# A change to a kernel

A Trainium2 kernel in raw Bass. Each change is traced through the code before it is run; then its result is given, and at the end why.

## The inputs

From the reference program:

~~~python
D_MODEL = 1024
BATCH = 1
SEQ = 256
DEPTH = 2
CHUNK = 64
GDN_HEADS = 8
GDN_DK = 128
GDN_DV = 128
GDN_CONV = 4
GDN_QK = GDN_HEADS * GDN_DK
GDN_V = GDN_HEADS * GDN_DV
GDN_IN = 2 * GDN_QK + 2 * GDN_V + 2 * GDN_HEADS
GDN_DT_MIN = 1e-3
GDN_DT_MAX = 1e-1
S5_GROUP = 16
S5_GROUPS = D_MODEL // S5_GROUP
S5_STATE = 64
S5_DT_MIN = 1e-3
S5_DT_MAX = 1e-1
D_FF = 11 * D_MODEL // 4
N_EXPERTS = 8
TOP_K = 2
D_FF_EXPERT = D_FF // 2
N_EVEN = (DEPTH + 1) // 2
N_ODD = DEPTH // 2
ALPHA = (2 * DEPTH) ** 0.25
BETA_INIT = (8 * DEPTH) ** -0.25
LN_EPS = 1e-5
NORM_EPS = 1e-6
DEPTH_2 = 1
PLE_DIM = 256
CONV_WIDTH = D_MODEL // 2
CONV_HEADS = 8
CONV_K = 3
SGU_WIDTH = D_MODEL // 2
SGU_HEADS = 8
SGU_HEAD_DIM = SGU_WIDTH // SGU_HEADS
CHUNK_2 = 128
MIX_WIDTH = CONV_WIDTH + SGU_WIDTH
IN_PROJ_WIDTH = 3 * CONV_WIDTH + 2 * SGU_WIDTH
N_GROUPS = 4
EXPERTS_PER_GROUP = 8
TOP_K_INNER = 2
D_EXPERT = D_MODEL // 2
EPS = 1e-6
_drawn_inputs = setup_inputs
def setup_inputs(seed=0):
    out = dict(first_inputs(seed))
    for name, value in second_inputs(seed + 1).items():
        if name != "x":
            out[name + "_2"] = value
    return out
def setup_inputs(seed=0):
    import zlib
    import numpy as np
    out = dict(_drawn_inputs(seed))
    spreads = {}
    factors = {'gdn_norm_g': 2.873,
     's5_lam_re': 8.0,
     's5_b_re': 3.083,
     's5_c_re': 3.142,
     'moe_b_router': 8.0,
     'g_sgu_2': 3.185,
     'b_group_2': 6.615,
     'b_router_2': 3.582,
     'g_ple_2': 7.891}
    for name, (base, spread) in spreads.items():
        noise = np.random.default_rng([zlib.crc32(name.encode()), seed]).standard_normal(out[name].shape)
        drawn = base * np.exp(spread * noise) if base else spread * noise
        out[name] = jnp.asarray(drawn.astype(out[name].dtype))
    for name, factor in factors.items():
        out[name] = (out[name] * factor).astype(out[name].dtype)
    return out
~~~

## The kernel

This version passes the check below. Parts that the changes do not touch are left out, as marked.

~~~python
from contextlib import ExitStack
from typing import NamedTuple
import numpy as np
import concourse.bass as bass
from concourse import mybir
F32 = mybir.dt.float32
F32R = mybir.dt.float32r
I32 = mybir.dt.int32
U32 = mybir.dt.uint32
ALU = mybir.AluOpType
ACT = mybir.ActivationFunctionType
AX = mybir.AxisListType
P = 128
SEQ, D = 256, 1024
HALVES, DC = SEQ // P, D // P
# ... lines 16 to 20 left out
S5_GROUPS, S5_STATE, S5_CH = 64, 64, 16
PAIRS = S5_GROUPS // 2
STEP = 4
NSTEP = SEQ // STEP
# ... lines 25 to 34 left out
UNIT = 4096
# ... lines 36 to 45 left out
        self.sem, self.n = sem, 0
# ... lines 47 to 50 left out
def program(nc, I, out, upto="all"):
    ctx = ExitStack()
    with ctx:
# ... lines 54 to 56 left out
        def sem(name):
            if name not in sems:
                sems[name] = ctx.enter_context(nc.semaphore(name))
            return sems[name]
# ... lines 61 to 100 left out
        g_t, beta, sp_t, sp_a = (cs(HALVES, HEADS) for _ in range(4))
        rn = cs(HALVES, 2 * HEADS)
        gc, eg, kd_s, kb_s, kbg_s, rq_s = (cs(HALVES, HEADS) for _ in range(6))
# ... lines 104 to 114 left out
        WORK, FFN_R_AT, K0_AT, SPLIT_AT, SPLIT = 30208, 20480, 26944, 9664, 4 * D + 4 * UNIT
        GX_AT = QKV * (2 * SEQ + TAPS - 1) + 2 * D
        GW_AT = GX_AT + D
        with nc.sbuf_tensor("sb_ring", [P, RING, UNIT], F32) as ring, \
                nc.sbuf_tensor("sb_xT", [P, DC, SEQ], F32) as xT, \
                nc.sbuf_tensor("sb_lnp", [P, 2, D], F32) as lnp, \
                nc.sbuf_tensor("sb_work", [P, WORK], F32) as work:
# ... lines 122 to 125 left out
        with nc.sbuf_tensor("sb_below_gw", [P, GW_AT], F32), \
                nc.sbuf_tensor("sb_gw_r", [P, 3, 2 * D], F32R) as gw_r:
# ... lines 128 to 157 left out
        sb("below_end", [P, WORK - SPLIT_AT - SPLIT])
        with nc.sbuf_tensor("sb_spare", [P, UNIT], F32) as spare:
            pass
        s5_in_high = sb("s5_in_high", [P, 4, D], F32R)
        def bc(ap, axis, n):
            a = ap.unsqueeze(axis)
# ... lines 164 to 176 left out
        dve_link = Chain(sem("dve_link"))
        NLOADS = 11
        def phase(n):
            return 4 * (1 + BARRIERS.index(n))
# ... lines 181 to 217 left out
            act.activation(dn_buffer(p), dn_piece(ring, p), ACT.Copy).then_inc(sem("dense_high"), 1)
        def dn_low(v, p):
            v.wait_ge(sem("dense_high"), p + 1)
# ... lines 221 to 260 left out
        def row_moments(v, n, h, ins):
# ... lines 262 to 266 left out
            v.reciprocal(rtmp[:, h, :], rtmp[:, h, :]).then_inc(sem("var_inv"), 1)
        def rows_at(n):
            return 4 * ROWS_WRITTEN.index(n)
# ... lines 270 to 318 left out
        def turn_evacuate(eng, n, gain, dst=None):
            for h in range(HALVES):
                turn_half_evacuate(eng, n, gain, dst, h)
        def turn_half_evacuate(eng, n, gain, dst, h):
            t = TSTAGE[n]
            for q in range(2):
                eng.wait_ge(sem("turned"), 4 * t + 2 * h + q + 1)
                o = (xT if dst is None else dst)[:, 4 * q:4 * q + 4, h * P:(h + 1) * P]
# ... lines 327 to 332 left out
        cw = Carver(work, 0, WORK)
# ... lines 334 to 343 left out
        S = cw(HEADS, P)
        c2 = Carver(work, 0, QKV * (SEQ + TAPS - 1))
# ... lines 346 to 365 left out
        def bank_own(b, part=0):
            return bank[b][:, HD * CHUNK * part:HD * CHUNK * (part + 1)].rearrange("p (i c) -> p i c", i=HD)
# ... lines 368 to 378 left out
        def gd_high(act, s):
# ... lines 380 to 386 left out
            elif r >= QKV:
                j, i = divmod(r - QKV, 4)
# ... lines 389 to 445 left out
        def awake(n, b):
            for _ in range(n):
                mm(bank[b][:, 0:P], ident, ident)
        def gdn_tensor(pe):
            for c in range(QKV):
# ... lines 451 to 461 left out
                if c in SUMS_AT:
                    head_sums(pe, SUMS_AT.index(c))
# ... lines 464 to 488 left out
            for c, t in enumerate((first64, last64)):
                ins = mm(bank[3][:, 64 + 16 * c:80 + 16 * c], t, g_all)
            ins.then_inc(sem("gates_ps"), 1)
            for G in range(NGRP):
# ... lines 493 to 506 left out
                for i in range(HD):
                    for c, r in enumerate(CH):
                        kk = kT[:, h0 + i, h * P + CHUNK * c:h * P + CHUNK * (c + 1)]
                        mm(bank_own(4 + G % 2)[r, i, :], kk, kk)
                for i in range(HD):
                    for c, r in enumerate(CH):
# ... lines 513 to 563 left out
            for G in range(NGRP):
# ... lines 565 to 573 left out
                for i in range(HD):
                    j = HD * G + i
                    for c, r in enumerate(CH):
# ... lines 577 to 646 left out
        def gdn_scalar(act):
# ... lines 648 to 690 left out
            def rows_scaled(G):
                h, h0 = G // 2, HD * (G % 2)
                act.wait_ge(sem("krows_ps"), G + 1)
                for dst, by in ((kd, kd_s), (kbg, kbg_s)):
                    for i in range(HD):
                        act.activation(dst[:, HD * G + i, :], bank[0][:, i * P:(i + 1) * P], ACT.Copy, scale=by[:, h, h0 + i:h0 + i + 1])
# ... lines 697 to 748 left out
        def gdn_vector(v):
# ... lines 750 to 779 left out
            v.reciprocal(rn[:, :, :], rn[:, :, :]).then_inc(sem("gates_vector"), 1)
            v.wait_ge(sem("gates_act"), 1)
            dve_link(v, v.tensor_scalar(beta[:, :, :], beta[:, :, :], 1.0, None, ALU.add))
            dve_link(v, v.reciprocal(beta[:, :, :], beta[:, :, :]))
# ... lines 784 to 858 left out
            def inverted(h):
# ... lines 860 to 865 left out
                v.reciprocal(o, m).then_inc(sem("oms_inv"), 1)
# ... lines 867 to 940 left out
                    norm_stats(v, 0, xres, h, j, ins)
                norm_half(v, 0, xres, xres, h)
            x_low(1)
        def gdn_gpsimd(g):
            g.memset(pick_one[:, 0:31], 0.0).then_inc(sem("zg_done"), 1)
            g.memset(pick_one[:, 31:32], 1.0).then_inc(sem("zg_done"), 1)
            g.memset(pick_one[:, 32:63], 0.0).then_inc(sem("zg_done"), 1)
            g.wait_ge(sem("small_loaded"), 16 * NLOADS)
            for h in range(HALVES):
                g.wait_ge(sem("z_done"), 4 + h + 1)
                z_h = zs[:, h, :].rearrange("p (e d) -> p e d", e=HEADS)
                g.tensor_tensor(z_h, z_h, bc(norm_g, 1, HEADS), ALU.mult).then_inc(sem("zg_done"), 1)
        def load_norm(eng, n):
            eng.dma_start(lnp[:, 0, :], I["ln_rows"][n, 0]).then_inc(sem("lnp_loaded"), 16)
            eng.dma_start(lnp[:, 1, :], I["ln_rows"][n, 1]).then_inc(sem("lnp_loaded"), 16)
        fw = Carver(work, 0, WORK)
        bt = fw(DC, 2 * STEP, P)
        y_at = fw.at
        y_re, y_im = ([None] * STEP for _ in range(2))
        for j in range(STEP):
            y_re[j], y_im[j] = fw(PAIRS, 32), fw(PAIRS, 32)
        s5_phase_at = fw.at
        cosT = fw(PAIRS, NSTEP)
        sinT = fw(PAIRS, NSTEP)
        assert fw.at == FFN_R_AT
        uT = fw(DC, SEQ)
        s5_hid = fw(DC, SEQ)
        rot_r, rot_i, pw_r, pw_i, decay4, pw_sq = (fw(PAIRS) for _ in range(6))
        s5_tmp_at = fw.at
        NP2 = DC * S5_STATE + PAIRS
# ... lines 971 to 985 stand in the diff
        ff_high = [lnp_r[:, 0, :], lnp_r[:, 1, :], k0_r[:, :]]
        ff_silu = [s5_hid[:, 6 + i, :] for i in range(2)]
        FF_ORDER = []
        for b, nch in enumerate(FF_BLOCKS * 2):
            for c in range(nch):
                FF_ORDER += [("g", b, c), ("u", b, c)] + ([("d", b, c - 2)] if c >= 2 else [])
            FF_ORDER += [("d", b, nch - 2), ("d", b, nch - 1)]
        FF_PIECES = len(FF_ORDER)
        NCH = 2 * sum(FF_BLOCKS)
        TWO_PI = 2 * np.pi
        C1 = float(np.float32(6.28125))
        C2 = float(np.float32(TWO_PI - C1))
        C2 = float(np.frombuffer((np.frombuffer(np.float32(C2).tobytes(), np.uint32) & 0xFFFFF000).tobytes(), np.float32)[0])
        C3 = float(np.float32(TWO_PI - C1 - C2))
        MAGIC = 1.5 * 2.0 ** 23
        PI_LO = float(np.nextafter(np.float32(np.pi), np.float32(0)))
        LOADS_S5 = 9
        def ff_unit(s):
            kind, b, c = FF_ORDER[s]
            return U_FFN + 3 * b + "gud".index(kind)
        def ff_piece(tile, s):
            kind, b, c = FF_ORDER[s]
            nch = FF_BLOCKS[b % 3]
            w = tile[:, ff_unit(s) % RING, 0:D * nch]
            if kind == "d":
                return w[:, D * c:D * (c + 1)]
            return w.rearrange("p (k n) -> p k n", k=DC)[:, :, c * P:(c + 1) * P]
        FF_LAST = FF_PIECES - 2
        def ff_buffer(s):
# ... lines 1015 to 1018 left out
        def ffn_tensor(pe):
            for s, (kind, b, c) in enumerate(FF_ORDER[:FF_LAST]):
# ... lines 1021 to 1046 left out
                    f = NCH - FF_PIECES + s
                    if h == 0:
                        pe.wait_ge(sem("ffn_split"), s + 1)
                        pe.wait_ge(sem("ffn_hid"), f + 1)
                    wh_, wl_, hh, hl = ff_buffer(s), ff_piece(ring_r, s), ff_hh[:, f % 3, :], ff_hl[:, f % 3, :]
                    for j in range(2):
                        n = slice(512 * j, 512 * j + 512)
                        o = bank[2 * h + j][:, :]
                        mm(o, hh[:, t], wh_[:, n], False, False)
                        mm(o, hl[:, t], wh_[:, n], False, False)
                        ins = mm(o, hh[:, t], wl_[:, n], False, f == NCH - 1)
                ins.then_inc(sem("ffn_used"), 1)
        def ffn_scalar(act):
            for s in range(FF_PIECES + 5):
                if s < FF_PIECES:
                    unit_ready(act, ff_unit(s))
                    if s >= 3:
                        act.wait_ge(sem("ffn_used"), s - 2)
                    act.activation(ff_buffer(s), ff_piece(ring, s), ACT.Copy).then_inc(sem("ffn_high"), 1)
                if 0 <= s - 3 < FF_PIECES and FF_ORDER[s - 3][0] == "g":
                    kind, b, c = FF_ORDER[s - 3]
                    f = ff_chunk(b, c)
                    act.wait_ge(sem("ffn_used"), s - 1)
                    if f >= 2:
                        act.wait_ge(sem("ffn_hid"), f - 1)
                    act.activation(ff_silu[f % 2], bank[4 + c][:, 0:SEQ], ACT.Silu).then_inc(sem("ffn_silu"), 1)
                if 0 <= s - 4 < FF_PIECES and FF_ORDER[s - 4][0] == "g":
                    kind, b, c = FF_ORDER[s - 4]
                    f = ff_chunk(b, c)
                    act.wait_ge(sem("ffn_mul"), f + 1)
# ... lines 1077 to 1097 stand in the diff
            assert FF_PIECES % 3 == 0
            for p in range(3):
                dn_high(act, D_S5IN + p)
            norm_scalar(act, 1)
            turn_evacuate(act, 1, None, xT_r)
        def ff_bc(f):
            b = 0
            while f >= FF_BLOCKS[b % 3]:
                f -= FF_BLOCKS[b % 3]
                b += 1
            return b, f
        def ffn_vector(v):
            for s in range(FF_PIECES + 5):
                if 0 <= s - 4 < FF_PIECES and FF_ORDER[s - 4][0] == "g":
                    kind, b, c = FF_ORDER[s - 4]
                    f = ff_chunk(b, c)
                    v.wait_ge(sem("ffn_silu"), f + 1)
                    v.tensor_tensor(ff_silu[f % 2], ff_silu[f % 2], bank[4 + c][:, SEQ:], ALU.mult).then_inc(sem("ffn_mul"), 1)
                if s < FF_PIECES:
                    v.wait_ge(sem("ffn_high"), s + 1)
                    v.tensor_tensor(ff_piece(ring_r, s), ff_piece(ring, s), ff_buffer(s).bitcast(F32), ALU.subtract)\
                     .then_inc(sem("ffn_split"), 1)
                if 0 <= s - 4 < FF_PIECES and FF_ORDER[s - 4][0] == "g":
                    f = ff_chunk(*FF_ORDER[s - 4][1:])
                    v.wait_ge(sem("ffn_hh"), f + 1)
                    v.tensor_tensor(ff_hl[:, f % 3, :], ff_silu[f % 2], ff_hh[:, f % 3, :].bitcast(F32), ALU.subtract)\
                     .then_inc(sem("ffn_hid"), 1)
                s5_prepare(v, s)
            for p in range(2):
                dn_low(v, D_S5IN + p)
            for h in range(HALVES):
                v.wait_ge(sem("ffn_used"), FF_LAST + h + 1)
                for j in range(2):
                    xs = xres[:, h, 512 * j:512 * j + 512]
                    ins = v.scalar_tensor_tensor(xs, xs, ALPHA, bank[2 * h + j][:, :], ALU.mult, ALU.add)
                    norm_stats(v, 1, xres, h, j, ins)
            norm_vector(v, 1, xres, xres)
            for h in range(HALVES):
                for q in range(2):
                    o = (slice(None), slice(4 * q, 4 * q + 4), slice(h * P, (h + 1) * P))
                    v.wait_ge(sem("xT_ready"), 4 + 2 * h + q + 1)
                    v.tensor_tensor(s5_x_low[o], bank3(2 * h + q), xT_r[o].bitcast(F32), ALU.subtract)\
                     .then_inc(sem("xl_ready"), 1)
            dn_low(v, D_S5IN + 2)
        def half_product(v, o, a_1, b_1, a_2, b_2, tmp, op):
            v.tensor_tensor(o, a_1, b_1, ALU.mult)
            dve_link(v, v.tensor_tensor(tmp, a_2, b_2, ALU.mult))
            dve_link(v, v.tensor_tensor(o, o, tmp, op))
        def s5_prepare(v, s):
            st = slice(DC * S5_STATE, NP2)
            l2 = slice(0, DC * S5_STATE)
            def rows2(t):
# ... lines 1150 to 1188 stand in the diff
                dve_link(v, v.tensor_tensor(rot_i, rot_r, rot_i, ALU.mult))
# ... lines 1190 to 1239 stand in the diff
                    if j == 1:
                        v.wait_ge(sem("s5_masked"), 16)
                    v.tensor_tensor(n_r, p_r, st1(ar), ALU.mult)
                if part == 1:
                    dve_link(v, v.tensor_tensor(tmp, p_i, st1(ai), ALU.mult))
                if part == 2:
                    dve_link(v, v.tensor_tensor(n_r, n_r, tmp, ALU.add))
                if part == 3:
                    v.tensor_tensor(n_i, p_i, st1(ar), ALU.mult)
                if part == 4:
                    dve_link(v, v.tensor_tensor(tmp, p_r, st1(ai), ALU.mult))
                if part == 5:
                    dve_link(v, v.tensor_tensor(n_i, n_i, tmp, ALU.subtract))
            def square():
                dve_link(v, v.tensor_tensor(pw_sq, pw_i, pw_i, ALU.mult))
                dve_link(v, v.tensor_tensor(pw_i, pw_r, pw_i, ALU.mult))
                dve_link(v, v.tensor_tensor(pw_i, pw_i, pw_i, ALU.add))
                dve_link(v, v.tensor_tensor(pw_r, pw_r, pw_r, ALU.mult))
                dve_link(v, v.tensor_tensor(pw_r, pw_r, pw_sq, ALU.subtract))
            def turn(m, lo, hi, part, first=0, n=PAIRS):
                i, a, o = slice(first, first + n), slice(lo, hi), slice(m + lo, m + hi)
                tmp = work[:, s5_tmp_at:s5_tmp_at + n * (hi - lo)].rearrange("p (a m) -> p a m", a=n)
                p_r, p_i = bc(pw_r[:, i], 2, hi - lo), bc(pw_i[:, i], 2, hi - lo)
                if part == 0:
# ... lines 1264 to 1283 stand in the diff
        rotb = [ft(8, PQ, NSTEP) for _ in range(2)]
        k_own = [ft(D).rearrange("p (z c) -> p z c", z=DC)] + [lnp[:, i, :].rearrange("p (z c) -> p z c", z=DC) for i in range(2)]
        d_diag = spare[:, 3 * D:4 * D].rearrange("p (z c) -> p z c", z=DC)
        dec_rows = [early[:, i:i + PQ, :].rearrange("p a (b t) -> p (a b) t", t=NSTEP) for i in (0, 10)]
        GLU_AT = 26112
        glu_s = work[:, GLU_AT:GLU_AT + D].rearrange("p (h n) -> p h n", h=HALVES)
        glu_t = work[:, GLU_AT + D:GLU_AT + D + 512]
        sums_T = work[:, SPLIT_AT:SPLIT_AT + DC * SEQ].rearrange("p (k t) -> p k t", k=DC)
        centred = work[:, XN_AT:XN_AT + 2 * D].rearrange("p (h d) -> p h d", h=HALVES)
        def s5_in():
            return psum[:, 2:2 + PQ, 0:2 * NSTEP].rearrange("p i (r t) -> p i r t", r=2)
        y_all = work[:, y_at:y_at + STEP * 2 * D].rearrange("p (n r a c) -> p n r a c", n=STEP, r=2, a=PAIRS)
# ... lines 1296 to 1302 stand in the diff
            ins.then_inc(sem("k0_ps"), 1)
        def s5_tensor(pe):
            def projected(c):
                if c >= 2:
                    pe.wait_ge(sem("s5_u_done"), c - 1)
                dn_columns_tensor(pe, D_S5IN + c, bank[c % 2][:, 0:SEQ], xT_r, s5_x_low)
            def driven(q):
                pe.wait_ge(sem("s5_u_done"), q + 1)
                if q >= 1:
                    pe.wait_ge(sem("s5_pre"), q)
                for ri in range(2):
                    for s in range(STEP):
                        for i in range(PQ):
                            r = slice(32 * i, 32 * i + 32)
                            ins = mm(s5_in()[:, i, ri, :],
                                     bt[r, q, 2 * s + ri, :], uT[r, q, s::STEP], s == 0, s == STEP - 1)
                ins.then_inc(sem("s5_in_ps"), 1)
            def read_out(z):
                if z == 0:
                    pe.wait_ge(sem("k0_done"), PQ * (STEP - 1))
                    pe.wait_ge(sem("s5_pool"), 5)
                if z >= 2:
                    pe.wait_ge(sem("s5_gelu"), 2 * (z - 1))
                yb = bank[6 + z % 2][:, 0:SEQ].rearrange("p (n s) -> p n s", s=STEP)
                u = uT[:, z, :].rearrange("p (n s) -> p n s", s=STEP)
                mm(yb[:, :, STEP - 1], d_diag[:, z, :], u[:, :, STEP - 1], True, False, skip_group_check=True)
                for n in range(STEP - 1):
                    mm(yb[:, :, n:STEP - 1], k_own[n][:, z, :], u[:, :, 0:STEP - 1 - n], False, False, skip_group_check=True)
                pe.wait_ge(sem("s5_post"), z + 1)
                for part, y in enumerate((y_re, y_im)):
                    hh = rotb[z % 2][:, 4 + part, :, :]
                    for i in range(PQ):
                        mm(yb[32 * i:32 * i + 32, :, STEP - 1], y[0][:, PQ * z + i, :], hh[:, i, :], False, part == 1,
                           skip_group_check=True)
                    for n in range(STEP - 1):
                        for i in range(PQ):
                            ins = mm(yb[32 * i:32 * i + 32, 1:, n], y[n + 1][:, PQ * z + i, :], hh[:, i, 0:NSTEP - 1], False, part == 1,
# ... lines 1340 to 1401 left out
        def s5_scalar(act):
# ... lines 1403 to 1414 left out
            for c in range(DC):
# ... lines 1416 to 1420 left out
                if c >= 3 and c - 3 < STEP - 1:
# ... lines 1422 to 1476 left out
        def s5_vector(v):
            def turning(t, q):
                return bc(t[:, PQ * q:PQ * (q + 1), :], 1, 2)
            def turned_in(q):
# ... lines 1481 to 1485 left out
                v.tensor_tensor(B[:, 0:2], drive, turning(cosT, q), ALU.mult)
                v.tensor_tensor(B[:, 2:4], drive, turning(sinT, q), ALU.mult).then_inc(sem("s5_pre"), 1)
# ... lines 1488 to 1499 left out
            def turned_out(z):
# ... lines 1501 to 1504 left out
                v.tensor_tensor(B[:, 4:6], B[:, 2:4], turning(cosT, z), ALU.mult)
                v.tensor_tensor(B[:, 6:8], B[:, 2:4], turning(sinT, z), ALU.mult).then_inc(sem("s5_out"), 1)
# ... lines 1507 to 1578 left out
        ew = Carver(work, 0, WORK)
# ... lines 1580 to 1584 left out
        e_silu = [ew(512) for _ in range(2)]
# ... lines 1586 to 1621 left out
        def pick_vector(v, src):
            top_vector(v, src)
            shape = [P, 2, HALVES, 8]
            dve_link(v, v.tensor_tensor(oh[:, :, :, :], iota[:, 0:8].unsqueeze(1).unsqueeze(1).to_broadcast(shape),
                                        topi[:, :, 0:2].rearrange("p h i -> p i h").unsqueeze(3).to_broadcast(shape), ALU.is_equal))
            v.tensor_tensor(gw[:, :, 0:1], top[:, :, 1:2], top[:, :, 0:1], ALU.subtract).then_inc(sem("top_diff"), 1)
        def weights_vector(v, n, wmul):
            v.wait_ge(sem("top_exp"), n + 1)
            dve_link(v, v.tensor_scalar(gw[:, :, 2:3], gw[:, :, 1:2], 1.0, None, ALU.add))
            dve_link(v, v.reciprocal(gw[:, :, 2:3], gw[:, :, 2:3]))
# ... lines 1632 to 1649 left out
        wh = [sw(HALF) for _ in range(SPLITS)]
        wl = [sw(HALF) for _ in range(SPLITS)]
# ... lines 1652 to 1655 left out
        def m1_pe_names(e):
# ... lines 1657 to 1661 left out
            return (["g0a", "g0b"] + (["c0", "c1", "c2", "c3"] if even and e > 0 else [])
                    + ["u0a", "u0b", "g1a", "g1b", "t0", "u1a", "u1b", "d0a", "d0b", "g2a", "g2b", "t1"]
                    + (["st"] if even else []) + ["u2a", "u2b"] + (["gs"] if even else [])
                    + (["x0", "x1", "x2"] if more else []) + ["d1a", "t2", "d1b"] + (["x3"] if more else []) + ["d2a", "d2b"])
        def m1_act_names(e):
# ... lines 1667 to 1671 left out
            return ((["y0", "y1"] if e > 0 else []) + ["s0", "th0", "s1", "th1", "s2"] + (["st", "gs"] if even else [])
# ... lines 1673 to 1701 left out
        def split_high(act, e, i):
            if i % 2 == 0:
                unit_ready(act, U_MOE1 + UNITS_EXPERT * e + i // 2)
            if NH * e + i >= SPLITS:
                be, bi = divmod(NH * e + i - SPLITS, NH)
# ... lines 1707 to 1715 left out
        def moe1_tensor(pe):
# ... lines 1717 to 1741 left out
            def up(e, name, o):
                n = FF_BLOCKS[int(name[1])] * P
                slots = slice(P * (e % 2), P * (e % 2) + P)
                for ab in range(2):
                    i = 2 * M1_STREAM.index(name) + ab
# ... lines 1747 to 1752 left out
            def turn(e, b, o):
                pe.wait_ge(dved, M1_DVE[e, f"h{b}"])
                for c in range(FF_BLOCKS[b]):
                    ins = pe.transpose(o[:, c * P:(c + 1) * P], e_hid[:, c * P:(c + 1) * P], ident)
                ins.then_inc(step, 1)
            def down(e, b, ab):
                i = 2 * M1_STREAM.index(f"d{b}") + ab
# ... lines 1760 to 1767 left out
            def down_last():
                i = 2 * M1_STREAM.index("d2")
# ... lines 1770 to 1793 left out
            for e in range(EXPERTS):
# ... lines 1795 to 1806 left out
                if not even:
                    pe.wait_ge(actd, M1_ACT[e - 1, "st"])
                elif e > 0:
                    pe.wait_ge(dved, M1_DVE[e, "c3"])
                turn(e, 0, bank[6])
# ... lines 1812 to 1816 left out
                turn(e, 1, bank[7])
# ... lines 1818 to 1838 left out
                turn(e, 2, bank[7])
# ... lines 1840 to 1849 left out
        def moe1_scalar(act):
# ... lines 1851 to 1887 left out
            for e in range(EXPERTS):
# ... lines 1889 to 1902 left out
                if even:
                    act.wait_ge(ped, M1_PE[e, "st"])
# ... lines 1905 to 2060 left out
        def home2(n):
            i = n % HOMES2
            if i < 3:
                return work[:, EXTRA_AT + UNIT * i:EXTRA_AT + UNIT * (i + 1)]
            if i == 3:
                return spare[:, :]
# ... lines 2067 to 2070 left out
            return work[:, SPLIT_AT + UNIT * (i - 4):SPLIT_AT + UNIT * (i - 3)]
        assert SPLIT_AT + 2 * UNIT <= EXTRA_AT and EXTRA_AT + 3 * UNIT <= WORK
        def m2_pe_names(g):
# ... lines 2074 to 2078 left out
            return (["k0", "k1"] + (["c0", "c1", "c2", "c3"] if g > 0 else []) + [f"k{i}" for i in range(2, DC)]
                    + (["st", "gs"] if even else []) + (["x0", "x1", "x2", "x3"] if more else []) + ["t", "d0", "d1", "d2", "d3"])
        def m2_act_names(g):
# ... lines 2082 to 2086 left out
            return ((["y0", "y1"] if g > 0 else []) + ["s"] + (["st", "gs"] if even else [])
# ... lines 2088 to 2106 left out
        def moe2_tensor(pe):
# ... lines 2108 to 2150 left out
            def turn(g):
                pe.wait_ge(dved, M2_DVE[g, "h"])
                for c in range(4):
                    ins = pe.transpose(bank[2][:, c * P:(c + 1) * P], e_hid[:, c * P:(c + 1) * P], ident)
                ins.then_inc(step, 1)
                pe.wait_ge(dved, M2_DVE[g, "t"])
# ... lines 2157 to 2162 left out
            for g in range(PACKS):
# ... lines 2164 to 2196 left out
                if more:
                    pe.wait_ge(dved, M2_DVE[g, "s1"])
                    pe.wait_ge(actd, M2_ACT[g - 1, "st"])
# ... lines 2200 to 2205 left out
                turn(g)
# ... lines 2207 to 2214 left out
            with pe.If(flag == 1):
                turn(LAST_PACK)
# ... lines 2217 to 2219 left out
            with pe.Else():
                turn(LAST_PACK)
                down_last()
                combine(LAST_PACK)
        def moe2_scalar(act):
# ... lines 2225 to 2256 left out
            for g in range(PACKS):
# ... lines 2258 to 2264 left out
                if even:
                    act.wait_ge(ped, M2_PE[g, "st"])
# ... lines 2267 to 2273 left out
        def moe2_vector(v):
# ... lines 2275 to 2289 left out
            in_group = ohG[:, :, :].unsqueeze(3).to_broadcast(by_group)
# ... lines 2291 to 2296 left out
            v.tensor_tensor(mask2[:, :, :].rearrange("p h (g e) -> p h g e", g=GROUPS2),
                            topi[:, :, :].unsqueeze(2).to_broadcast(by_group), in_group, ALU.mult).then_inc(sem("mask_ready"), 1)
# ... lines 2299 to 2308 left out
            def selected(pair):
                for h in range(HALVES):
                    o = sel_pair[:, h, :].rearrange("p (o e s) -> p o e s", o=2, e=PACK)
                    shape = [P, 2, PACK, SLOTS2]
                    v.tensor_tensor(o, iota[:, 0:SLOTS2].unsqueeze(1).unsqueeze(1).to_broadcast(shape),
                                    rank2[:, 2 * pair:2 * pair + 2, h, :].unsqueeze(3).to_broadcast(shape), ALU.is_equal).then_inc(step, 1)
# ... lines 2315 to 2328 left out
            dve_link(v, v.reciprocal(gw[:, :, 5:6], gw[:, :, 5:6]))
# ... lines 2330 to 2333 left out
            dve_link(v, v.tensor_tensor(own_logits, top[:, :, :].unsqueeze(2).to_broadcast(by_group), in_group, ALU.mult))
# ... lines 2335 to 2396 left out
        def overflow_body_tensor(pe, n):
            nb, x = len(OVER_BLOCKS[n]), OVER_X[n]
            step = sem(f"over_step{n}")
            with pe.Fori(0, OVER_EXPERTS[n]) as it:
                over_wait(pe, n, it, 1)
                for c in range(DC):
                    for h in range(HALVES):
                        for part in x:
                            mm(bank[7 - c // 4][:, (c % 4) * P:(c % 4 + 1) * P], part[:, h, c * P:(c + 1) * P], sel[:, h, :],
                               h == 0 and part is x[0], h == HALVES - 1 and part is x[-1])
# ... lines 2407 to 2409 left out
                for b, nch in enumerate(OVER_BLOCKS[n]):
# ... lines 2411 to 2436 left out
        def overflow_scalar(act, n):
            nb = len(OVER_BLOCKS[n])
            step = sem(f"over_step{n}")
            with act.If(over_flag(act, n) == 1):
                with act.Fori(0, OVER_EXPERTS[n]) as it:
# ... lines 2442 to 2449 left out
                    for b, nch in enumerate(OVER_BLOCKS[n]):
# ... lines 2451 to 2459 left out
        def overflow_vector(v, n, flag=None):
# ... lines 2461 to 2463 left out
            with v.If((over_flag(v, n) if flag is None else flag) == 1):
                v.tensor_scalar(iota_over, iota, float(OVER_FIRST[n] + 1), None, ALU.add).then_inc(step, 1)
                with v.Fori(0, OVER_EXPERTS[n]) as it:
                    over_wait(v, n, it, 0)
                    for h in range(HALVES):
                        v.tensor_scalar(sel[:, h, :], iota_over, rank[:, h, it].unsqueeze(1), None, ALU.is_equal)
                    for h in range(HALVES):
                        ins = v.tensor_scalar(selg[:, h, :], iota_over, rank[:, h, it].unsqueeze(1), gate[:, h, it].unsqueeze(1),
                                              ALU.is_equal, ALU.mult)
                    ins.then_inc(step, 1)
                    for b, nch in enumerate(OVER_BLOCKS[n]):
# ... lines 2475 to 2487 left out
        mw = Carver(work, moe_end, WORK)
# ... lines 2489 to 2502 left out
        w_ple = work[:, X2_AT:X2_AT + 2 * D].rearrange("p (k n) -> p k n", k=2)
        pT = front[:, PT_AT:].rearrange("p (k t) -> p k t", k=2)
        ple_whole = work[:, 0:DC * SEQ].rearrange("p (k t) -> p k t", k=DC)
        x2_whole = work[:, X2_AT:X2_AT + DC * SEQ].rearrange("p (k t) -> p k t", k=DC)
        assert X2_AT + 3 * DC * SEQ <= moe_end and s5_tmp_at == S5_TMP, (moe_end, s5_tmp_at)
# ... lines 2508 to 2524 left out
        def mix2_tensor(pe):
# ... lines 2526 to 2560 left out
            for p, (j, i) in enumerate(WOUT2_ORDER):
# ... lines 2562 to 2607 left out
        def mix2_loads(act):
            for name, dst in (("wsT", wsT), ("g_sgu", g_sgu)):
                act.dma_start(dst, I[name]).then_inc(sem("mix2_loaded"), 16)
# ... lines 2611 to 2644 left out
        def mix2_vector(v):
# ... lines 2646 to 2685 left out
            for h in range(HALVES):
# ... lines 2687 to 2690 left out
                v.reciprocal(vrs[:, h, :], vrs[:, h, :]).then_inc(sem("v_var"), 1)
# ... lines 2692 to 2754 left out
        def sums_evacuate(v):
            for m, i in enumerate(QUARTERS):
# ... lines 2757 to 2759 left out
        def sums_round(act):
            for m, i in enumerate(QUARTERS):
                act.wait_ge(sem("xT_ready"), 4 * TSTAGE[6] + m + 1)
                act.activation(quarter(xT_r, i), quarter(ple_whole, i), ACT.Copy).then_inc(sem("x_rounded"), 1)
        def sums_split(v):
            for m, i in enumerate(QUARTERS):
# ... lines 2766 to 2848 left out
        def _(sp):
# ... lines 2850 to 2869 left out
                    sp.wait_ge(sem("dense_used"), D_GLU + 4 * (u - U_GLU + 1))
                elif u < U_WIN2:
                    sp.wait_ge(sem("m1_split"), 2 * (u - U_MOE1 + 1))
                elif u < U_WOUT2:
                    sp.wait_ge(sem("dense_used"), D_WIN2 + 4 * (u - U_WIN2 + 1))
                elif u < U_MOE2:
                    sp.wait_ge(sem("dense_used"), D_WOUT2 + 6 + 2 * (u - U_WOUT2))
            def dense_phase(first, n):
                for u in range(first, first + n):
                    released(u - RING)
                    dense(u, first)
            for i in range(4):
                sp.dma_start(ring[:, 0, i * D:(i + 1) * D], I["w_dense"][DENSE_AT[U_QKV]][:, i * D:(i + 1) * D])\
                  .then_inc(sem(f"piece_loaded{i}" if i < 3 else "unit_loaded0"), 16)
            for u in range(1, RING):
                dense(u, U_QKV)
            for name, dst in (("w_ba", w_ba), ("a_log", a_log), ("dt_bias", dt_bias),
                              ("norm_g", norm_g), ("consts", consts[:, :, :]), ("early", early[:, :, :]), ("x_rows", xres[:, :, :]),
                              ("g_cols", g_cols), ("conv2_w", conv2_w), ("b_sp", b_sp), ("s5_d", s5_d)):
                sp.dma_start(dst, I[name]).then_inc(sem("small_loaded"), 16)
            load_norm(sp, 0)
            for name, dst in (("w_r1", w_r1), ("b_r1", b_r1), ("w_r2", w_r2), ("b_r2", b_r2), ("ln_cols", ln_cols)):
                sp.dma_start(dst, I[name]).then_inc(sem("router_loaded"), 16)
            for u in range(RING, U_Z):
                released(u - RING)
                dense(u, U_QKV)
            dense_phase(U_Z, 2)
            dense_phase(U_WOUT, 2)
            if LAST >= 2:
                for u in range(U_FFN, U_S5IN):
# ... lines 2900 to 2906 stand in the diff
                    if i < 6:
                        load(u, I["ffn_wide"][e, i])
                    else:
                        load(u, I["ffn_last"][e, i - 6], 3 * D)
            if LAST >= 3:
                released(U_S5IN - RING)
                src = I["w_dense"][DENSE_AT[U_S5IN]]
                for i in range(4):
                    sp.dma_start(ring[:, U_S5IN % RING, i * D:(i + 1) * D], src[:, i * D:(i + 1) * D])\
                      .then_inc(sem(f"piece_loaded{i}" if i < 3 else f"unit_loaded{U_S5IN % RING}"), 16)
                released(U_S5IN + 1 - RING)
                dense(U_S5IN + 1, U_S5IN)
                for i in (1, 0):
                    sp.wait_ge(sem("ffn_used"), FF_PIECES - 2 - 2 * i)
                    sp.dma_start(lnp[:, i, :], I["ln_rows"][1, i]).then_inc(sem("lnp_loaded"), 16)
                dense_phase(U_GLU, 4)
            if LAST >= 4:
                WIDE, NARROW = ("g0", "u0", "g1", "u1", "d0", "d1"), ("g2", "u2", "d2")
                def expert_load(e, j):
                    s = M1_STREAM[j]
                    u = U_MOE1 + UNITS_EXPERT * e + j
                    released(u - RING)
                    if s in WIDE:
                        load(u, I["moe1_wide"][e, WIDE.index(s)])
                    else:
                        load(u, I["moe1_last"][e, NARROW.index(s)], 3 * D)
                for e in range(EXPERTS):
                    for j in range(UNITS_EXPERT):
                        expert_load(e, j)
                overflow_sync(sp, 0)
            def unit_read(n):
                g, j = divmod(n, UNITS_PACK)
                sp.wait_ge(sem("m2_pe"), M2_PE[g, M2_UNIT_STEP[j]])
            def pack_load(n, cols=slice(0, UNIT)):
                g, j = divmod(n, UNITS_PACK)
# ... lines 2942 to 2988 left out
        def _(pe):
# ... lines 2990 to 3022 left out
        def _(act):
# ... lines 3024 to 3049 left out
        def _(v):
# ... lines 3051 to 3075 left out
        def _(g):
# ... lines 3077 to 3094 left out
    I = {name: nc.dram_tensor(name, a.shape, F32, kind="ExternalInput").ap() for name, a in arrays.items()}
# ... lines 3096 to 3117 left out
def layouts(inp):
# ... lines 3119 to 3143 left out
    pair = 2 * np.arange(PAIRS)[None, :] + (np.arange(P) // S5_STATE)[:, None]
    state = np.arange(P)[:, None] % S5_STATE
    def both(lam):
        return np.concatenate([lam[chan].reshape(P, -1), lam[pair, state]], axis=1)
    A["lam_re"], A["lam_im"] = both(inp["s5_lam_re"][0]), both(inp["s5_lam_im"][0])
    A["log_dt"] = both(np.repeat(inp["s5_log_dt"][0][:, None], S5_STATE, axis=1))
    def paired(t):
        o = np.zeros((2, S5_STATE, PAIRS, 2, S5_CH), f32)
        t = t.reshape(PAIRS, 2, S5_STATE, S5_CH)
        for g in range(2):
            o[g, :, :, g, :] = t[:, g].transpose(1, 0, 2)
        return o.reshape(P, PAIRS, 32)
    for part in ("re", "im"):
        b, c = inp["s5_b_" + part][0], inp["s5_c_" + part][0]
        A["c_" + part] = paired(c.transpose(0, 2, 1))
        A["b1_" + part] = paired(b)
        A["b2_" + part] = b[chan, :, (np.arange(P) % S5_CH)[:, None]]
# ... lines 3161 to 3193 left out
    A["moe1_wide"] = np.stack([np.stack([b0[0], b0[1], b1[0], b1[1], b0[2], b1[2]]) for b0, b1, _ in exps])
    A["moe1_last"] = np.stack([np.stack(b2) for _, _, b2 in exps])
# ... lines 3196 to 3201 left out
~~~

## The check

Each version is built for the chip and then run in the instruction-level simulator with its race detector on. The run must end, and the outputs must be finite and agree with the reference within bounds. A version can fail by a data race, a semaphore race, a deadlock, NaN or inf, wrong values, a read of memory that it has not written, or a refusal by the build. The simulator fills memory that was never written with NaN and refuses most reads of bytes that still belong to an earlier tile.

## Change 1, to the kernel above

~~~diff
--- before.py
+++ after.py
@@ -971,15 +971,15 @@
         fp = Carver(work, s5_tmp_at, WORK)
         rho, sn, ar, ai = (fp(NP2) for _ in range(4))
         assert fp.at == K0_AT
-        bbar_r, bbar_i = (work[:, WORK - (2 - i) * D:WORK - (1 - i) * D].rearrange("p (a b) -> p a b", a=PAIRS) for i in range(2))
+        b1_re, b1_im = (work[:, WORK - (2 - i) * D:WORK - (1 - i) * D].rearrange("p (a b) -> p a b", a=PAIRS) for i in range(2))
         assert K0_AT + D <= WORK - 2 * D
         fp = Carver(work, 0, y_at)
         lam_re, lam_im, dt, lr, th, kk_, t0 = (fp(NP2) for _ in range(7))
         t1 = spare[:, 3 * D:3 * D + NP2]
         cc_ = Carver(work, s5_phase_at, s5_phase_at + 2 * PAIRS * NSTEP)
-        b1_re, b1_im, m1 = cc_(PAIRS, 32), cc_(PAIRS, 32), cc_(PAIRS, 32)
+        c_re, c_im, m1 = cc_(PAIRS, 32), cc_(PAIRS, 32), cc_(PAIRS, 32)
         cc_ = Carver(work, y_at + 4 * D, y_at + 2 * STEP * D)
-        b2_re, b2_im, br_, bi_, m2, abr, abi = (cc_(DC, S5_STATE) for _ in range(7))
+        b2_re, b2_im, m2, abr, abi = (cc_(DC, S5_STATE) for _ in range(5))
         fr = Carver(ffn_r, 0, 3 * D + 2 * SEQ)
         xl = fr(DC, SEQ)
         ff_hh, ff_hl = fr(3, SEQ), fr(3, SEQ)
@@ -1077,21 +1077,21 @@
                     if f >= 3:
                         act.wait_ge(sem("ffn_used"), FF_ORDER.index(("d",) + ff_bc(f - 3)) + 1)
                     act.activation(ff_hh[:, f % 3, :], ff_silu[f % 2], ACT.Copy).then_inc(sem("ffn_hh"), 1)
-                if s == 3:
+                if s == 5:
                     act.wait_ge(sem("s5_loaded"), 16 * LOADS_S5)
                     act.activation(dt, dt, ACT.Exp).then_inc(sem("s5_polar"), 1)
-                for i, at_ in enumerate((26, 29, 33, 37)):
+                for i, at_ in enumerate((22, 28, 32, 36)):
                     if at_ <= s < at_ + 2:
                         if s == at_:
                             act.wait_ge(sem("s5_drive"), i + 1)
-                        t, plane = ((br_, bi_), (abr, abi))[i % 2][s - at_], 2 * (STEP - 1 - i) + s - at_
+                        t, plane = ((b2_re, b2_im), (abr, abi))[i % 2][s - at_], 2 * (STEP - 1 - i) + s - at_
                         for g2 in range(2):
                             act.activation(bt[:, :, plane, S5_STATE * g2:S5_STATE * (g2 + 1)], t[:, :, :], ACT.Copy,
                                            scale=half_mask[:, g2:g2 + 1]).then_inc(sem("s5_masked"), 1)
-                if s == 6:
+                if s == 7:
                     act.wait_ge(sem("s5_args"), 1)
                     act.activation(rho, lr, ACT.Exp).then_inc(sem("s5_polar"), 1)
-                if s == 8:
+                if s == 11:
                     act.wait_ge(sem("s5_args"), 2)
                     act.activation(sn, th, ACT.Sin).then_inc(sem("s5_polar"), 1)
                     act.activation(t0, th, ACT.Sin, scale=0.5).then_inc(sem("s5_polar"), 1)
@@ -1150,39 +1150,39 @@
                 return t[:, l2].rearrange("p (q s) -> p q s", q=DC)
             def st1(t):
                 return bc(t[:, st], 2, 32)
-            if s == 4:
+            if s == 5:
                 v.wait_ge(sem("s5_polar"), 1)
                 v.tensor_tensor(lr, lam_re, dt, ALU.mult).then_inc(sem("s5_args"), 1)
                 dve_link(v, v.tensor_tensor(th, lam_im, dt, ALU.mult))
-            if s == 5:
+            if s == 6:
                 dve_link(v, v.tensor_scalar(kk_, th, 1.0 / TWO_PI, MAGIC, ALU.mult, ALU.add))
                 dve_link(v, v.tensor_scalar(kk_, kk_, MAGIC, None, ALU.subtract))
+            if s == 7:
                 dve_link(v, v.scalar_tensor_tensor(th, kk_, -C1, th, ALU.mult, ALU.add))
-            if s == 6:
+            if s == 8:
                 dve_link(v, v.scalar_tensor_tensor(th, kk_, -C2, th, ALU.mult, ALU.add))
                 dve_link(v, v.scalar_tensor_tensor(th, kk_, -C3, th, ALU.mult, ALU.add))
+            if s == 9:
                 v.tensor_scalar(th, th, PI_LO, -PI_LO, ALU.min, ALU.max).then_inc(sem("s5_args"), 1)
-            if s == 7:
-                dve_link(v, v.tensor_tensor(kk_, lam_re, lam_re, ALU.mult))
-                dve_link(v, v.tensor_tensor(t1, lam_im, lam_im, ALU.mult))
-                dve_link(v, v.tensor_tensor(kk_, kk_, t1, ALU.add))
-            if s == 8:
-                dve_link(v, v.reciprocal(kk_, kk_))
             if s == 10:
-                v.tensor_scalar(y_im[0], y_im[0], -1.0, None, ALU.mult)
-            if s == 11:
+                v.tensor_tensor(kk_[:, st], lam_re[:, st], lam_re[:, st], ALU.mult)
+                dve_link(v, v.tensor_tensor(t1[:, st], lam_im[:, st], lam_im[:, st], ALU.mult))
+                dve_link(v, v.tensor_tensor(kk_[:, st], kk_[:, st], t1[:, st], ALU.add))
+                dve_link(v, v.reciprocal(kk_[:, st], kk_[:, st]))
+            if s == 13:
                 v.wait_ge(sem("s5_polar"), 4)
                 dve_link(v, v.tensor_tensor(t0, t0, t0, ALU.mult))
                 dve_link(v, v.tensor_scalar(t0, t0, -2.0, 1.0, ALU.mult, ALU.add))
-            if s == 12:
-                dve_link(v, v.tensor_tensor(t1[:, st], t0[:, st], t0[:, st], ALU.mult))
+            if s == 14:
+                v.tensor_tensor(ar, rho, t0, ALU.mult)
+                dve_link(v, v.tensor_tensor(ai, rho, sn, ALU.mult))
+            if s == 15:
+                v.tensor_tensor(t1[:, st], t0[:, st], t0[:, st], ALU.mult)
                 dve_link(v, v.tensor_tensor(rot_r, sn[:, st], sn[:, st], ALU.mult))
                 dve_link(v, v.tensor_tensor(rot_r, t1[:, st], rot_r, ALU.subtract))
                 dve_link(v, v.tensor_tensor(t1[:, st], t0[:, st], sn[:, st], ALU.mult))
                 dve_link(v, v.tensor_scalar(rot_i, t1[:, st], 2.0, None, ALU.mult))
-            if s == 13:
-                v.tensor_tensor(ar, rho, t0, ALU.mult)
-                v.tensor_tensor(ai, rho, sn, ALU.mult)
+            if s == 16:
                 dve_link(v, v.tensor_tensor(decay4, rho[:, st], rho[:, st], ALU.mult))
                 dve_link(v, v.tensor_tensor(t1[:, st], rot_r, rot_r, ALU.mult))
                 dve_link(v, v.tensor_tensor(pw_sq, rot_i, rot_i, ALU.mult))
@@ -1190,50 +1190,48 @@
                 v.tensor_tensor(rot_r, t1[:, st], pw_sq, ALU.subtract)
                 v.tensor_scalar(rot_i, rot_i, 2.0, None, ALU.mult)
                 dve_link(v, v.tensor_tensor(decay4, decay4, decay4, ALU.mult))
-            if s == 14:
-                dve_link(v, v.tensor_scalar(t0, ar, 1.0, None, ALU.subtract))
-                v.tensor_tensor(rho, t0, lam_re, ALU.mult)
-                dve_link(v, v.tensor_tensor(t1, ai, lam_im, ALU.mult))
-            if s == 15:
-                dve_link(v, v.tensor_tensor(rho, rho, t1, ALU.add))
-                v.tensor_tensor(sn, ai, lam_re, ALU.mult)
-                dve_link(v, v.tensor_tensor(t1, t0, lam_im, ALU.mult))
-            if s == 16:
-                dve_link(v, v.tensor_tensor(sn, sn, t1, ALU.subtract))
-                v.tensor_tensor(rho, rho, kk_, ALU.mult)
-                dve_link(v, v.tensor_tensor(sn, sn, kk_, ALU.mult))
             if s == 17:
-                v.tensor_tensor(bbar_r, b1_re[:, :, :], st1(rho), ALU.mult)
+                dve_link(v, v.tensor_scalar(t0[:, st], ar[:, st], 1.0, None, ALU.subtract))
+                v.tensor_tensor(rho[:, st], t0[:, st], lam_re[:, st], ALU.mult)
+                dve_link(v, v.tensor_tensor(t1[:, st], ai[:, st], lam_im[:, st], ALU.mult))
+                dve_link(v, v.tensor_tensor(rho[:, st], rho[:, st], t1[:, st], ALU.add))
+                v.tensor_tensor(rho[:, st], rho[:, st], kk_[:, st], ALU.mult)
             if s == 18:
-                dve_link(v, v.tensor_tensor(m1[:, :, :], b1_im[:, :, :], st1(sn), ALU.mult))
+                v.tensor_tensor(sn[:, st], ai[:, st], lam_re[:, st], ALU.mult)
+                dve_link(v, v.tensor_tensor(t1[:, st], t0[:, st], lam_im[:, st], ALU.mult))
+                dve_link(v, v.tensor_tensor(sn[:, st], t1[:, st], sn[:, st], ALU.subtract))
+                dve_link(v, v.tensor_tensor(sn[:, st], sn[:, st], kk_[:, st], ALU.mult))
+                v.tensor_copy(t1[:, st], rot_i).then_inc(sem("s5_drive"), 1)
             if s == 19:
-                dve_link(v, v.tensor_tensor(bbar_r, bbar_r, m1[:, :, :], ALU.subtract))
-                v.tensor_tensor(bbar_i, b1_re[:, :, :], st1(sn), ALU.mult)
+                v.tensor_tensor(y_re[0], c_re[:, :, :], st1(rho), ALU.mult)
             if s == 20:
-                dve_link(v, v.tensor_tensor(m1[:, :, :], b1_im[:, :, :], st1(rho), ALU.mult))
+                dve_link(v, v.tensor_tensor(m1[:, :, :], c_im[:, :, :], st1(sn), ALU.mult))
             if s == 21:
-                dve_link(v, v.tensor_tensor(bbar_i, bbar_i, m1[:, :, :], ALU.add))
+                dve_link(v, v.tensor_tensor(y_re[0], y_re[0], m1[:, :, :], ALU.add))
             if s == 22:
-                half_product(v, br_[:, :, :], b2_re[:, :, :], rows2(rho), b2_im[:, :, :], rows2(sn), m2[:, :, :], ALU.subtract)
+                v.tensor_tensor(y_im[0], c_re[:, :, :], st1(sn), ALU.mult)
             if s == 23:
-                half_product(v, bi_[:, :, :], b2_re[:, :, :], rows2(sn), b2_im[:, :, :], rows2(rho), m2[:, :, :], ALU.add)
-                v.tensor_copy(cosT[:, :, 1:2], rot_r.unsqueeze(2)).then_inc(sem("s5_drive"), 1)
+                dve_link(v, v.tensor_tensor(m1[:, :, :], c_im[:, :, :], st1(rho), ALU.mult))
+            if s == 24:
+                dve_link(v, v.tensor_tensor(y_im[0], y_im[0], m1[:, :, :], ALU.subtract))
             for i, at_ in enumerate((25, 29, 33)):
-                p_r, p_i, n_r, n_i = ((br_, bi_, abr, abi), (abr, abi, br_, bi_))[i % 2]
+                p_r, p_i, n_r, n_i = ((b2_re, b2_im, abr, abi), (abr, abi, b2_re, b2_im))[i % 2]
                 if s == at_:
                     if i >= 1:
                         v.wait_ge(sem("s5_masked"), 4 * i)
                     half_product(v, n_r[:, :, :], p_r[:, :, :], rows2(ar), p_i[:, :, :], rows2(ai), m2[:, :, :], ALU.subtract)
-                if s == at_ + 1:
+                if s == at_ + 2:
                     half_product(v, n_i[:, :, :], p_r[:, :, :], rows2(ai), p_i[:, :, :], rows2(ar), m2[:, :, :], ALU.add)
-                    v.tensor_copy(sinT[:, :, 1:2], rot_i.unsqueeze(2)).then_inc(sem("s5_drive"), 1)
-            if s == 24:
+                    v.tensor_copy(t1[:, st], rot_i).then_inc(sem("s5_drive"), 1)
+            if s == 26:
                 v.memset(cosT[:, :, 0:1], 1.0)
                 v.memset(sinT[:, :, 0:1], 0.0)
+                v.tensor_copy(cosT[:, :, 1:2], rot_r.unsqueeze(2))
+                v.tensor_copy(sinT[:, :, 1:2], rot_i.unsqueeze(2))
                 v.tensor_copy(pw_r, rot_r)
                 dve_link(v, v.tensor_copy(pw_i, rot_i))
-            if 45 <= s < 45 + 6 * (STEP - 1):
-                j, part = divmod(s - 45, 6)
+            if 49 <= s < 49 + 6 * (STEP - 1):
+                j, part = divmod(s - 49, 6)
                 p_r, p_i, n_r, n_i = y_re[j], y_im[j], y_re[j + 1], y_im[j + 1]
                 tmp = work[:, s5_tmp_at:s5_tmp_at + D].rearrange("p (a b) -> p a b", a=PAIRS)
                 if part == 0:
@@ -1264,20 +1262,20 @@
                     half_product(v, cosT[:, i, o], cosT[:, i, a], p_r, sinT[:, i, a], p_i, tmp, ALU.subtract)
                 else:
                     half_product(v, sinT[:, i, o], cosT[:, i, a], p_i, sinT[:, i, a], p_r, tmp, ALU.add)
-            for at_, m in ((27, 2), (31, 4), (35, 8)):
+            for at_, m in ((28, 2), (32, 4), (36, 8)):
                 if s == at_:
                     square()
                     turn(m, 0, m, 0)
-                if s == at_ + 1:
+                if s == at_ + (2 if m < 8 else 1):
                     turn(m, 0, m, 1)
-            if s == 37:
+            if s == 38:
                 square()
-            if s in (38, 39):
-                turn(16, 0, 16, s - 38)
-            if s == 40:
+            if s in (39, 40):
+                turn(16, 0, 16, s - 39)
+            if s == 41:
                 square()
             for i in range(4):
-                if s == 41 + i:
+                if s == 42 + 2 * i:
                     turn(32, 16 * (i // 2), 16 * (i // 2) + 16, i % 2)
         ft = Carver(work, s5_tmp_at, WORK)
         PQ = PAIRS // DC
@@ -1296,7 +1294,7 @@
         own_all = psum[:, 6:8, 0:DC // 2 * (STEP - 1) * 32].rearrange("p b (q n c) -> p b q n c", q=DC // 2, n=STEP - 1)
         def own_step(pe):
             for q in range(DC):
-                for part, b in enumerate((bbar_r, bbar_i)):
+                for part, b in enumerate((b1_re, b1_im)):
                     for i in range(PQ):
                         ins = mm(own_all[32 * i:32 * i + 32, q // 4, q % 4, :, :], b[:, PQ * q + i, :],
                                  y_all[:, 0:STEP - 1, part, PQ * q + i, :], part == 0, part == 1, skip_group_check=True)
@@ -2900,7 +2898,7 @@
                     e, i = divmod(u - U_FFN, 9)
                     if u == U_FFN + RING:
                         sp.wait_ge(sem("phase_done"), phase(1))
-                        for name, dst in (("lam_re", lam_re), ("lam_im", lam_im), ("log_dt", dt), ("c_re", y_re[0]), ("c_im", y_im[0]),
+                        for name, dst in (("lam_re", lam_re), ("lam_im", lam_im), ("log_dt", dt), ("c_re", c_re), ("c_im", c_im),
                                           ("b1_re", b1_re), ("b1_im", b1_im), ("b2_re", b2_re), ("b2_im", b2_im)):
                             sp.dma_start(dst, I[name]).then_inc(sem("s5_loaded"), 16)
                     released(u - RING)
~~~

### Trace

1. The diff, hunk by hunk.
   - Buffers: `bbar_r/bbar_i` at `WORK-2D` become `b1_re/b1_im`. The carve at `s5_phase_at` becomes `c_re, c_im, m1`. `br_, bi_` disappear, so `b2_re, b2_im, m2, abr, abi` remain.
   - Scalar: Exp moves to s=5, the second Exp to 7, Sin to 11. Masked copies move to 22, 28, 32, 36, with `b2_*` as source at 22 and 32.
   - Vector: the phases are respaced. The coefficient is formed on `[:, st]` only and multiplies C into `y_re[0], y_im[0]`. `s5_drive` is raised by copies into `t1`.
   - Turns move to 28..48 and the y powers to 49..66.
   - `own_step` reads `b1_*`. DMA puts C in `c_re/c_im`.

2. Algebra. With F = (a-1)/lam, F_re = (t0·lam_re + ai·lam_im)·kk_, and that is `rho`. The new `sn` is `t1 - sn` = t0·lam_im - ai·lam_re, times kk_, so sn = -F_im. C·F has real part c_re·rho + c_im·sn, which matches the ADD at s=21. The old code negated `y_im[0]`; the new one forms c_re·sn - c_im·rho = -(c_re·F_im + c_im·rho), so the removed negation is folded in. The recurrence `n_r = p_r·ar + p_i·ai`, `n_i = p_i·ar - p_r·ai` keeps that convention. F multiplies once per path: `bt` holds raw B powers, and `own_step` multiplies raw B by scaled C. Is the index right? `paired` puts (group, state) on partitions and pairs on columns, as the `st` columns do.

3. Addresses. `bt` is 8·8·128 = 8192 words, so `y_at` = 8192. The y planes run to 16384 = `s5_phase_at`, and cosT/sinT to 20480, which agrees with the assert. `s5_tmp_at` = 20480+2048+2048+192 = 24768, and four of 544 give 26944 = K0_AT. C occupies cosT (16384..18432) and m1 starts sinT. The b2 carve is 12288..14848, inside `y_re[2]` onward. `b1` takes 28160..30208, above K0_AT+D = 27968.

4. Does the DMA into `b1` or C hit live data? The loads follow `sp.wait_ge(sem("phase_done"), phase(1))`, the same wait that already covered loads all over `work`. The FFN buffers shown (`ff_hh`, `ff_hl`, `xl` within 20480..24064, `ff_silu` at 24064..24576, `k0_r`) stay clear of 28160. The old planes also lived there until `own_step`; only the start of life is earlier. Carving left out is not judged.

5. Polar chain. Act s=5 waits s5_loaded 144 and raises polar to 1; vector s=5 waits 1 and raises args to 1. Act s=7 waits that and raises polar to 2. Vector s=9 raises args to 2; act s=11 waits 2 and raises polar to 4; vector s=13 waits 4. Every wait meets an increment from an earlier or equal iteration. At s=5 Act issues `ffn_high` 6 before the Exp, so vector can arrive there. No cycle forms.

6. Vector reads after unlinked writes. ScalarE and VectorE queues are strict FIFO, but the Trainium skill says the DRAIN does not make a same-engine read-after-write safe, so each needs an intervening wait. At s=10 `kk_` is written bare, the linked `t1` follows, then the sum reads both. At s=14 `ar` precedes linked `ai`. At s=15 `t1` precedes linked `rot_r`; its first reader is the subtraction after that link. At s=17 `rho` precedes linked `t1`; the final bare `rho` is followed by three links in s=18 before s=19 reads it. At s=18 `sn` precedes linked `t1`. At s=19/20 and 22/23 the bare `y_*[0]` is followed by linked `m1`. Waiting on the later VectorE instruction covers its FIFO predecessor, and every pair has such a wait.

7. Overwrites in the same stretch. s=17 replaces `t0` and `rho`: `t0` was last read before the links of s=15, and `rho` was read for `decay4` in a linked op at s=16. `sn` is replaced at s=18; its reads ended at linked ops in s=15. `rot_i` is bare at s=16, but the linked `decay4` follows it, before the copy at s=18 reads it.

8. Act writes `bt` over `lam`, `kk_`, `lr`. At s=22 planes 6,7 cover words 768..1023, 1792..2047, 2816..3071: parts of `lam_im`, `lr` and `kk_`. Could vector still read `kk_` or `lam_im`? Act waits `s5_drive` 1, raised by the copy at s=18 placed after `dve_link(... sn, kk_ ...)`. Nothing later reads `lam_*`, `kk_` or `t0`. The increment therefore protects the overwrite; raw `b2` itself is covered by Act's own s5_loaded wait at s=5.

9. The b2/ab ping-pong. s=25 and 27 make abr, abi from b2 and raise drive to 2; Act at 28 waits 2. Act 22, 23 give masked 4, awaited by vector at 29 before it writes `b2_re`. s=31 finishes and drive is 3; Act 32, 33 give 12. Vector 33 waits 8, given by Act 28, 29, before it writes `abr`; 35 gives drive 4, and Act 36, 37 reach 16. The copy raising drive comes after `half_product`'s last linked op, so the products have landed. At s=55 (j=1) vector waits masked 16 before writing `y_re[2]` over b2. Of the y planes, s=49..54 write only `y_re[1], y_im[1]` at 10240..12287, below 12288.

10. C against cosT/sinT. The last read of `c_re`, `c_im` is s=22/23 and of `m1` s=24, both behind links. First phase writes are at s=26, and `cosT[1]`, `sinT[1]` are now set there, before the turns. Did any reader lose the old copies at 23 and 26? The first turn is s=28, after the linked `pw_i` copy.

11. Turns. square at 28, parts at 28 and 30; 32 and 34; 36 and 37; square 38, turns 39, 40; square 41, turns 42, 44, 46, 48. No square falls between the two parts of a turn. Temporary 24768..25279 overlaps `rho`, dead after s=23. The y temporary 24768..25791 ends below `ar` at 25856 and is first written at s=50, after the last turn.

12. Length. 49+18-1 = 66. D_FF = 2816 gives 22 chunks, and NCH = 2·sum(FF_BLOCKS); with three pieces each FF_PIECES is 66 if the two agree, so the loop reaches s=70. The last y step fits. The call of `own_step` is left out.

13. `t1` is `spare[:, 3D:3D+544]`, which `d_diag` also uses, and its last write moves from s=16 to s=35. Could another engine fill `d_diag` earlier? The writer's lines are left out; only `pe.wait_ge(sem("s5_pool"), 5)` shows it belongs to the S5 phase. No printed line shows a conflict.

14. PE now reads DMA-written `b1` directly. Act's s5_loaded wait, then polar and vector's work, precede the y planes that the same matmuls need, so any wait covering y covers b1. Shapes match: `b[:, PQ*q+i, :]` is 32 columns, fp32 on both sides.

15. Weighing: the algebra, counts and aliasing close. The riskiest new access is the late `t1` copy into `spare`, whose other user is unseen; next is Act's `bt` write at s=22, closed by the `s5_drive` increment at s=18. The forecast is that the version passes, with a race over `spare` or the early b1 region as the remaining doubt.

Verdict before the run: it passes the check (chance of passing: 83 in 100).

### Result

The version passed the check.

## Why change 1 passed

A near version failed with a data race:

~~~text
RaceCondition: Single-core race (core 0)
READ(sb_spare) without proper synchronization with prior op WRITE(sb_s5_in_high) which is Activation instruction #350, but this READ is only synchronized with Activation instructions through #349.
Prior Instruction I-11165 : ACT Activation wait:S[piece_loaded0]>=32 out=[dt.float32r@sb_s5_in_high_set:[[4096, 128], [1, 1024]]] in=[dt.float32@sb_ring_set+4096:[[12288, 128], [1, 1024]], 0, 1, 0] func=ActivationFunctionType.Copy  update:S[dense_high]++1
[cut]
~~~

From that version to this one:

~~~diff
--- before.py
+++ after.py
@@ -1231,9 +1231,8 @@
                 v.tensor_copy(pw_r, rot_r)
                 dve_link(v, v.tensor_copy(pw_i, rot_i))
-            powers = (45, 47, 49, *range(51, 66))
-            if s in powers:
-                j, part = divmod(powers.index(s), 6)
+            if 49 <= s < 49 + 6 * (STEP - 1):
+                j, part = divmod(s - 49, 6)
                 p_r, p_i, n_r, n_i = y_re[j], y_im[j], y_re[j + 1], y_im[j + 1]
-                tmp = spare[:, 0:D].rearrange("p (a b) -> p a b", a=PAIRS)
+                tmp = work[:, s5_tmp_at:s5_tmp_at + D].rearrange("p (a b) -> p a b", a=PAIRS)
                 if part == 0:
                     if j == 1:
@@ -1272,10 +1271,10 @@
             if s == 38:
                 square()
-            if s in (39, 41):
-                turn(16, 0, 16, (s - 39) // 2)
-            if s == 43:
+            if s in (39, 40):
+                turn(16, 0, 16, s - 39)
+            if s == 41:
                 square()
             for i in range(4):
-                if s == 44 + 2 * i:
+                if s == 42 + 2 * i:
                     turn(32, 16 * (i // 2), 16 * (i // 2) + 16, i % 2)
         ft = Carver(work, s5_tmp_at, WORK)
~~~

The easiest place to break is the scratch of the last power steps. The window `49 <= s < 49 + 6 * (STEP - 1)` runs to s=66. Act's last loop work is the `ff_hh` copy at s=65 (chunk 21, whose gate piece is 61 of 66). After it Act goes to `dn_high(act, D_S5IN + p)`, with no printed wait there on Vector's power steps.

The line that keeps it right is `tmp = work[:, s5_tmp_at:s5_tmp_at + D]...`, words 24768 to 25791. `rho` and `sn` there are dead after s=23, and the turns, which borrow 24768 to 25279, now end at s=48, one step before the powers start.

The near version put that scratch in `spare[:, 0:D]`, its last part at s=65, with turns until s=50. The message names ACT #350 writing `sb_s5_in_high` with no offset, 1024 words per partition: piece 0. It reports that write as overlapping a read of `sb_spare`. The reader, likely the s=65 step subtracting `tmp`, is ordered only through #349, likely that `ff_hh` copy, awaited by `v.wait_ge(sem("ffn_hh"), f + 1)`. The deciding rule, from code and message: with no wait by Act on those reads, scratch read to the loop's end must stay out of the bytes Act fills next.

`t1` also lies in `spare`, but from 3D, and its last write is at s=35.

On a chip. No chip run of this version is shown, and a pass in the simulator leaves that open.

The trace in hindsight. The forecast was right. Step 11 decided most: turns end at 48, powers start at 49, and the scratch ends at word 25791, below `ar`.

Step 13 is false in "its last write moves from s=16 to s=35": the old last `t1` write is at s=15 (`t0` times `lam_im`), and s=16 only reads it. Step 7 is false in "`t0` was last read before the links of s=15": the linked `t1` product of `t0` and `sn` inside s=15 reads it. Step 8 is false in "At s=22 planes 6,7": s=22 writes only plane 6, and plane 7 follows at s=23, under the same wait.

Step 13 named only `d_diag` as the other user; the message shows `sb_s5_in_high` there too. Step 15's doubts over `spare` and `b1` are settled for the simulator. Steps 4, 12, 13 and 14 rest partly on left-out lines, among them carving, the block sizes, the filler of `d_diag` and the call of `own_step`.

To carry over. When a software-pipelined stretch is shifted towards its loop's end, list what the other engine writes right after its own last loop step, and check that the scratch of the final steps shares no bytes with it unless a wait orders the two, nor with the neighbouring stage's scratch while that stage still runs.
